# Encoder block with mLSTM, differential attention, gated merge and convolutional FFN

A Trainium2 kernel in Tile, and a series of changes to it. Each change is traced through the code, then its result is given.

The kernel normalises and transposes the input into hi and lo F32R tiles, then runs `mlstm`, `attention` and `merge_ffn` in turn, passing `ha_d`, `hb_d` and `sig_d` through DRAM tiles. Each projection uses `mm3`, three matmuls over hi and lo parts, accumulated in a PSUM tile that ScalarE or VectorE then empties. Most weights come in through `load_w`, which makes two granules; each takes one slot of `wraw` (two slots), `whi` and `wlo` (three slots each). Gate pieces, 32 in all and four to a weight group, are spread over the end of `mlstm` and over `attention`, mostly in its `filler`. The waits for data are derived from the tiles that instructions read and write; a tile takes its slot at its first write, in code order within its tag, and where all slots are taken only once an earlier tile has been released.

## The inputs

The reference program's inputs, by name, type and shape:

~~~text
x: float32 [1, 1024, 1024]
norm1: float32 [1, 1024]
w_in: float32 [1, 1024, 8208]
gate_bias: float32 [1, 16]
m_out_norm: float32 [1, 1024]
q_norm: float32 [1, 64]
k_norm: float32 [1, 64]
lam_q1: float32 [1, 64]
lam_k1: float32 [1, 64]
lam_q2: float32 [1, 64]
lam_k2: float32 [1, 64]
a_out_norm: float32 [1, 128]
p_a: float32 [1, 1024, 1024]
p_b: float32 [1, 1024, 1024]
w_o: float32 [1, 1024, 1024]
norm2: float32 [1, 1024]
w_up: float32 [1, 1024, 5632]
conv_w: float32 [1, 3, 1, 5632]
conv_b: float32 [1, 5632]
w_down: float32 [1, 2816, 1024]
~~~

## The kernel

This version passes the check below.

~~~python
from contextlib import ExitStack
import numpy as np
import concourse.bass as bass
import concourse.tile as tile
from concourse import mybir
from concourse.masks import make_identity
from concourse._compat import with_exitstack
F32 = mybir.dt.float32
F32R = mybir.dt.float32r
AF = mybir.ActivationFunctionType
ALU = mybir.AluOpType
AX = mybir.AxisListType
PSUM = bass.MemoryType.PSUM
DRAM = bass.MemoryType.DRAM
P = 128
S = 1024
D = 1024
KT = D // P
NB = S // P
MH, MQK, MV = 4, 128, 256
AH, DH, DV = 8, 64, 128
DFF = 2816
NFF = DFF // P
EPS = 1e-6
LAM_INIT = 0.2
O_MQ, O_MK, O_MV, O_MO, O_MG = 0, 512, 1024, 2048, 3072
O_AQ, O_AK, O_AV, O_GA, O_GB = 3088, 4112, 5136, 6160, 7184
NEG = -1.0e30
MG = 4
def bc(ap, shape):
    return ap.broadcast_to(shape)
class Kern:
    def __init__(self, nc, tc, ctx, I):
        self.nc, self.tc, self.I = nc, tc, I
        self.wp = ctx.enter_context(tc.tile_pool(name="wp", bufs=1))
        self.cp = ctx.enter_context(tc.tile_pool(name="cp", bufs=1))
        self.dr = ctx.enter_context(tc.tile_pool(name="dr", bufs=1, space=DRAM))
        self.n = 0
        self.gst, self.ng = {}, 0
    def nm(self, s):
        self.n += 1
        return f"{s}_{self.n}"
    def psum(self, ctx, small, nbig=2):
        self.nbig = nbig
        self.pp = ctx.enter_context(self.tc.tile_pool(name=self.nm("pp"), bufs=1, space=PSUM, reuse_waits="tile"))
        self.sm = small
    def big(self, dt=F32):
        return self.pp.tile([P, 1024], dt, tag="big", bufs=self.nbig, name=self.nm("big"))
    def small(self, dt=F32, tag="sm"):
        return self.pp.tile([P, 512], dt, tag=tag, bufs=self.sm[tag], name=self.nm(tag))
    def split(self, hi, lo, src, lo_eng=None):
        self.nc.scalar.copy(hi, src)
        (lo_eng or self.nc.vector).tensor_tensor(lo, src, hi.bitcast(F32), op=ALU.subtract)
    def wgran(self, loads, lo_eng=None):
        nc = self.nc
        raw = self.wp.tile([P, 1024], F32, tag="wraw", bufs=2, name=self.nm("wraw"))
        for view, src in loads:
            nc.sync.dma_start(view(raw), src)
        hi = self.wp.tile([P, 1024], F32R, tag="whi", bufs=3, name=self.nm("whi"))
        lo = self.wp.tile([P, 1024], F32R, tag="wlo", bufs=3, name=self.nm("wlo"))
        self.split(hi, lo, raw, lo_eng)
        return hi, lo
    def load_w(self, srcs, lo_eng=None):
        gr = []
        for g in range(2):
            loads, off = [], 0
            for s in srcs:
                n = s.shape[-1]
                loads.append((
                    lambda r, o=off, n=n: r.rearrange("p (k c) -> p k c", k=4)[:, :, o:o + n],
                    s[g * 512:(g + 1) * 512].rearrange("(k p) c -> p k c", p=P)))
                off += n
            hi, lo = self.wgran(loads, lo_eng)
            gr.append((hi.rearrange("p (k c) -> p k c", k=4), lo.rearrange("p (k c) -> p k c", k=4)))
        return lambda k: (gr[k // 4][0][:, k % 4], gr[k // 4][1][:, k % 4])
    def mm3(self, ps, a, b, start, stop):
        mm = self.nc.tensor.matmul
        mm(ps, a[0], b[0], start=start, stop=False)
        mm(ps, a[0], b[1], start=False, stop=False)
        mm(ps, a[1], b[0], start=False, stop=stop)
    def proj_cm(self, ps, w, c0, x, half):
        for _ in self.proj_cm_g(ps, w, c0, x, half):
            pass
    def proj_cm_g(self, ps, w, c0, x, half):
        t = slice(half * 512, half * 512 + 512)
        for k in range(KT):
            wh, wl = w(k)
            self.mm3(ps, (wh[:, c0:c0 + P], wl[:, c0:c0 + P]),
                     (x[0][k][:, t], x[1][k][:, t]), k == 0, k == KT - 1)
            if k % 2 == 1:
                yield
    def proj_tm(self, ps, w, x, blk):
        for _ in self.proj_tm_g(ps, w, x, blk):
            pass
    def proj_tm_g(self, ps, w, x, blk):
        t = slice(blk * P, blk * P + P)
        for k in range(KT):
            self.mm3(ps, (x[0][k][:, t], x[1][k][:, t]), w(k), k == 0, k == KT - 1)
            if k % 4 == 3:
                yield
    def gate_w(self, gg):
        if gg not in self.gst and gg < 8:
            off = (O_GA, O_GB)[gg // 4] + (gg % 4) * 256
            self.gst[gg] = self.load_w([self.I["w_in"][0][:, off:off + 256]], self.nc.gpsimd)
    def gates(self, count, pool, ahead=False):
        for _ in range(count):
            n = self.ng
            if n >= 32:
                return
            self.ng += 1
            m, half, gidx = (n // 2) % 8, n % 2, n // 16
            self.gate_w(n // 4)
            if ahead and n % 4 == 2:
                self.gate_w(n // 4 + 1)
            ps = self.small(tag="pj")
            yield from self.proj_cm_g(ps, self.gst[n // 4], (m % 2) * P, self.xn, half)
            tg = pool.tile([P, 512], F32, tag="tg", bufs=1, name=self.nm("tg"))
            self.nc.scalar.activation(tg, ps, AF.Tanh, scale=0.5)
            self.nc.sync.dma_start(self.sig_d[gidx][m * P:(m + 1) * P, half * 512:half * 512 + 512], tg)
def rstd_pow(K, out, ss, n, scr, width):
    K.nc.vector.tensor_scalar(scr, ss, 1.0 / n, EPS, op0=ALU.mult, op1=ALU.add)
    K.nc.gpsimd.tensor_tensor(out, scr, K.mhalf[:scr.shape[0], :width], op=ALU.pow)
def norm_transpose(K, xb, xT, gain, tmp, g4):
    nc = K.nc
    for half in range(2):
        xs = []
        for b4 in range(4):
            blk = half * 4 + b4
            x = xb(blk)
            ss = tmp.tile([P, 2], F32, tag="nss", bufs=8, name=K.nm("nss"))
            o = g4("nxs")
            nc.scalar.activation(o, x, AF.Square, accum_out=ss[:, 0:1])
            r = tmp.tile([P, 1], F32, tag="nr", bufs=8, name=K.nm("nr"))
            rstd_pow(K, r, ss[:, 0:1], D, ss[:, 1:2], 1)
            nc.vector.tensor_scalar(o, x, r, None, op0=ALU.mult)
            xs.append(o)
        for k in range(KT):
            ps = K.small()
            for b4 in range(4):
                nc.tensor.transpose(ps[:, b4 * P:(b4 + 1) * P], xs[b4][:, k * P:(k + 1) * P], K.ident)
            t = slice(half * 512, half * 512 + 512)
            nc.scalar.activation(xT[0][k][:, t], ps, AF.Copy, scale=gain[:, k:k + 1])
            nc.vector.scalar_tensor_tensor(xT[1][k][:, t], ps, gain[:, k:k + 1],
                                           xT[0][k][:, t].bitcast(F32), op0=ALU.mult, op1=ALU.subtract)
def mlstm(K, xn, gate_bias, ha_d):
    nc, tc, I = K.nc, K.tc, K.I
    w_in = I["w_in"][0]
    V, G, A, T = nc.vector, nc.gpsimd, nc.scalar, nc.tensor
    R = 36
    with tc.tile_pool(name="ml", bufs=1, reuse_waits="tile") as mp, ExitStack() as es:
        K.psum(es, {"pj": 2, "cr": 4}, 1)
        def row(tag="rA", bufs=None):
            return mp.tile([R, 1024], F32, tag="r4", bufs=9, name=K.nm("row"))
        def c8(name):
            return mp.tile([R, 8], F32, tag=name, name=name)
        mom = K.cp.tile([P, 8], F32, tag="mom", name="mom")
        nc.sync.dma_start(mom, I["m_out_norm"][0].rearrange("(k p) -> p k", p=P))
        V.tensor_scalar(mom, mom, 0.5, None, op0=ALU.mult)
        def project(h):
            wqk = K.load_w([w_in[:, O_MQ + h * 128:O_MQ + h * 128 + 128], w_in[:, O_MK + h * 128:O_MK + h * 128 + 128]])
            qT = mp.tile([P, 1024], F32, tag="qT", bufs=2, name=K.nm("qT"))
            kT = mp.tile([P, 1024], F32, tag="kT", bufs=1, name=K.nm("kT"))
            for dst, c0, sc in ((qT, 0, 1.0), (kT, 128, MQK ** -0.5)):
                for half in range(2):
                    ps = K.small(tag="pj")
                    K.proj_cm(ps, wqk, c0, xn, half)
                    A.activation(dst[:, half * 512:half * 512 + 512], ps, AF.Copy, scale=sc)
            kt = mp.tile([P, 8, P], F32, tag="kt", bufs=2, name=K.nm("kt"))
            for half in range(2):
                ps = K.small(tag="cr")
                for j in range(4):
                    c_ = half * 4 + j
                    T.transpose(ps[:, j * P:(j + 1) * P], kT[:, c_ * P:(c_ + 1) * P], K.ident)
                A.copy(kt[:, half * 4:half * 4 + 4, :].rearrange("p c d -> p (c d)"), ps)
            wv = K.load_w([w_in[:, O_MV + h * MV:O_MV + (h + 1) * MV]])
            va = mp.tile([P, 8, MV + 1], F32, tag="va", bufs=2, name=K.nm("va"))
            G.memset(va[:, :, MV:MV + 1], 1.0)
            for bp in range(4):
                ps = K.small(tag="pj")
                for j in range(2):
                    K.proj_tm(ps[:, j * MV:(j + 1) * MV], wv, xn, bp * 2 + j)
                A.copy(va[:, bp * 2:bp * 2 + 2, 0:MV], ps.rearrange("p (j v) -> p j v", j=2))
            return qT, kT, kt, va
        cur = project(0)
        graw = mp.tile([P, 8, 16], F32, tag="graw", name="graw")
        nc.sync.dma_start(graw, w_in[:, O_MG:O_MG + 16].rearrange("(k p) c -> p k c", p=P))
        gwh = K.wp.tile([P, 8, P], F32R, tag="whi", bufs=3, name="gwh")
        gwl = K.wp.tile([P, 8, P], F32R, tag="wlo", bufs=3, name="gwl")
        G.memset(gwh.bitcast(F32), 0.0)
        G.memset(gwl.bitcast(F32), 0.0)
        rb = mp.tile([R, 2], F32, tag="rb", name="rb")
        V.memset(rb, 0.0)
        for j, (src, dst) in enumerate(((0, 0), (8, 32), (4, 64), (12, 96))):
            A.copy(gwh[:, :, dst:dst + 4], graw[:, :, src:src + 4])
            V.tensor_tensor(gwl[:, :, dst:dst + 4], graw[:, :, src:src + 4],
                            gwh[:, :, dst:dst + 4].bitcast(F32), op=ALU.subtract)
            p0 = dst % 64
            nc.sync.dma_start(rb[p0:p0 + 4, j // 2:j // 2 + 1],
                              gate_bias[src:src + 4].rearrange("(p o) -> p o", o=1))
        gi, gf = row(), row()
        for half in range(2):
            ps = K.small(tag="pj")
            K.proj_cm(ps, lambda k: (gwh[:, k], gwl[:, k]), 0, xn, half)
            t = slice(half * 512, half * 512 + 512)
            A.activation(gi[:, t], ps[0:R], AF.Identity, bias=rb[:, 0:1])
            A.activation(gf[:, t], ps[64:64 + R], AF.Identity, bias=rb[:, 1:2])
        def ch(r):
            return r.rearrange("p (c l) -> p c l", l=P)
        FW, BW = slice(0, 4), slice(32, 36)
        rst, rneg = row(), row()
        G.memset(rst, 1.0)
        G.memset(rneg, 0.0)
        for rows, pos in ((FW, 0), (BW, P - 1)):
            G.memset(ch(rst)[rows, :, pos:pos + 1], 0.0)
            G.memset(ch(rneg)[rows, :, pos:pos + 1], NEG)
        e = row()
        A.activation(e, gf, AF.Abs)
        A.activation(e, e, AF.Exp, scale=-1.0)
        A.activation(e, e, AF.Ln, bias=1.0)
        V.scalar_tensor_tensor(gf, gf, 0.0, e, op0=ALU.min, op1=ALU.subtract)
        b, M = row(), row()
        G.memset(b, 0.0)
        G.memset(M, 0.0)
        g, me, mn, mpv, ml = c8("g8"), c8("me8"), c8("mn8"), c8("mp8"), c8("ml8")
        for t_ in (g, me, mn, mpv):
            G.memset(t_, 0.0)
        def scan(dst, a_, b_, rows, n, rev, op0, op1, init):
            s = slice(n - 1, None, -1) if rev else slice(0, n)
            V.tensor_tensor_scan(dst[rows, s], a_[rows, s], b_[rows, s], init, op0=op0, op1=op1)
        for rows, rev in ((FW, False), (BW, True)):
            scan(b, rst, gf, rows, 1024, rev, ALU.mult, ALU.add, 0.0)
        V.tensor_tensor(gi, gi, b, op=ALU.subtract)
        c = gi
        for rows, rev in ((FW, False), (BW, True)):
            scan(M, rneg, c, rows, 1024, rev, ALU.add, ALU.max, NEG)
        for rows, pos in ((FW, P - 1), (BW, 0)):
            V.tensor_copy(g[rows].rearrange("p (c o) -> p c o", o=1), ch(b)[rows, :, pos:pos + 1])
            V.tensor_copy(me[rows].rearrange("p (c o) -> p c o", o=1), ch(M)[rows, :, pos:pos + 1])
        V.tensor_tensor(ml, g, me, op=ALU.add)
        for rows, rev in ((FW, False), (BW, True)):
            scan(mn, g, ml, rows, 8, rev, ALU.add, ALU.max, 0.0)
        V.tensor_copy(mpv[FW, 1:8], mn[FW, 0:7])
        V.tensor_copy(mpv[BW, 0:7], mn[BW, 1:8])
        gm, a1 = c8("gm8"), c8("a18")
        V.tensor_tensor(gm, g, mn, op=ALU.subtract)
        V.tensor_tensor(a1, gm, mpv, op=ALU.add)
        A.activation(a1, a1, AF.Exp)
        def b8(t_):
            return bc(t_.rearrange("p (c o) -> p c o", o=1), [R, 8, P])
        nu = M
        V.tensor_tensor(ch(nu), ch(M), b8(mpv), op=ALU.max)
        u_d = K.dr.tile([R, 1024], F32, tag="u_d", name="u_d")
        iw_d = K.dr.tile([R, 1024], F32, tag="iw_d", name="iw_d")
        a1_d = K.dr.tile([R, 8], F32, tag="a1_d", name="a1_d")
        un, e2, iw, e1 = row(), row(), row(), row()
        A.mul(un, nu, -1.0)
        G.dma_start(u_d, un)
        G.dma_start(a1_d, a1)
        V.tensor_tensor(ch(iw), b8(mpv), ch(nu), op=ALU.subtract)
        A.activation(iw, iw, AF.Exp)
        G.dma_start(iw_d, iw)
        V.tensor_tensor(e2, b, nu, op=ALU.add)
        A.activation(e2, e2, AF.Exp, scale=-1.0)
        V.tensor_tensor(ch(e1), ch(c), b8(gm), op=ALU.add)
        A.activation(e1, e1, AF.Exp)
        cols = []
        for nme, r_ in (("cT", c), ("e1T", e1), ("e2T", e2)):
            ps = K.small(tag="cr")
            for j in range(8):
                T.transpose(ps[:, j * R:(j + 1) * R], r_[:, j * P:(j + 1) * P], K.ident[:R, :R])
            t_ = mp.tile([P, 8, R], F32, tag=nme, name=nme)
            A.copy(t_.rearrange("p c r -> p (c r)"), ps[:, :8 * R])
            cols.append(t_)
        cT, e1T, e2T = cols
        a1b = mp.tile([P, 2, 32], F32, tag="a1b", name="a1b")
        for d in range(2):
            src = a1_d[32 * d:32 * d + 4, :].rearrange("r c -> (r c)").rearrange("(o n) -> o n", o=1)
            G.dma_start(a1b[:, d, :], bc(src, [P, 32]))
        def ogate(h):
            wo = K.load_w([w_in[:, O_MO + h * MV:O_MO + (h + 1) * MV]])
            t1 = mp.tile([P, 2, 1024], F32, tag="t1", bufs=1, name=K.nm("t1"))
            for cb in range(2):
                for half in range(2):
                    ps = K.small(tag="pj")
                    K.proj_cm(ps, wo, cb * P, xn, half)
                    A.activation(t1[:, cb, half * 512:half * 512 + 512], ps, AF.Tanh, scale=0.5)
            return t1
        def core(h, qT, kT, kt, va):
            st = K.big()
            for j in range(8):
                t = slice(j * P, (j + 1) * P)
                T.matmul(st[:, t], kT[:, t], qT[:, t], start=True, stop=True)
            dirs = []
            for d in range(2):
                rr = 32 * d + h
                pm = mp.tile([P, 1024], F32, tag="r4", bufs=9, name=K.nm("pm"))
                G.dma_start(pm, bc(u_d[rr:rr + 1, :], [P, 1024]))
                for j in range(8):
                    t = slice(j * P, (j + 1) * P)
                    A.activation(pm[:, t], pm[:, t], AF.Exp, bias=cT[:, j, rr:rr + 1])
                sg = 1 if d == 0 else -1
                G.affine_select(ch(pm), ch(pm), pattern=[[0, 8], [sg, P]], compare_op=ALU.is_ge,
                                fill=0.0, base=0, channel_multiplier=-sg)
                V.tensor_tensor(pm, st, pm, op=ALU.mult)
                qs = mp.tile([P, 1024], F32, tag="r4", bufs=9, name=K.nm("qs"))
                G.dma_start(qs, bc(iw_d[rr:rr + 1, :], [P, 1024]))
                G.tensor_tensor(qs, qT, qs, op=ALU.mult)
                kw = mp.tile([P, 8, P], F32, tag="r4", bufs=9, name=K.nm("kw"))
                V.tensor_tensor(kw, kt, bc(e1T[:, :, rr:rr + 1], [P, 8, P]), op=ALU.mult)
                dirs.append([pm, qs, kw, None])
            hs = mp.tile([P, 8, MV], F32, tag="hs", bufs=1, name=K.nm("hs"))
            for i in range(8):
                for d in range(2):
                    rr = 32 * d + h
                    pm, qs, kw, C = dirs[d]
                    j = i if d == 0 else 7 - i
                    t = slice(j * P, (j + 1) * P)
                    nps = K.small(tag="cr")
                    T.matmul(nps[:, :MV + 1], pm[:, t], va[:, j, :], start=True, stop=i == 0)
                    if i > 0:
                        T.matmul(nps[:, :MV + 1], qs[:, t], C, start=False, stop=True)
                    if i < 7:
                        kv = K.small(tag="cr")
                        T.matmul(kv[:, :MV + 1], kw[:, j, :], va[:, j, :], start=True, stop=True)
                        Cn = mp.tile([P, MV + 1], F32, tag="C", bufs=4, name=K.nm("C"))
                        if i == 0:
                            V.tensor_copy(Cn, kv[:, :MV + 1])
                        else:
                            V.scalar_tensor_tensor(Cn, C, a1b[:, d, h * 8 + j:h * 8 + j + 1], kv[:, :MV + 1],
                                                   op0=ALU.mult, op1=ALU.add)
                        dirs[d][3] = Cn
                    dn = mp.tile([P, 2], F32, tag="dn", bufs=4, name=K.nm("dn"))
                    V.tensor_scalar(dn[:, 0:1], nps[:, MV:MV + 1], -1.0, e2T[:, j, rr:rr + 1], op0=ALU.mult, op1=ALU.max)
                    V.tensor_tensor(dn[:, 0:1], dn[:, 0:1], nps[:, MV:MV + 1], op=ALU.max)
                    V.reciprocal(dn[:, 1:2], dn[:, 0:1])
                    if i < 4:
                        A.activation(hs[:, j, :], nps[:, :MV], AF.Copy, scale=dn[:, 1:2])
                    else:
                        V.scalar_tensor_tensor(hs[:, j, :], nps[:, :MV], dn[:, 1:2], hs[:, j, :],
                                               op0=ALU.mult, op1=ALU.add)
            ss = mp.tile([P, 16], F32, tag="mss", bufs=2, name=K.nm("mss"))
            junk = mp.tile([P, MV], F32, tag="mjunk", bufs=1, name=K.nm("mjunk"))
            for j in range(8):
                A.activation(junk, hs[:, j, :], AF.Square, accum_out=ss[:, j:j + 1])
            r8 = mp.tile([P, 8], F32, tag="mr8", bufs=2, name=K.nm("mr8"))
            rstd_pow(K, r8, ss[:, 0:8], MV, ss[:, 8:16], 8)
            for j in range(8):
                V.tensor_scalar(hs[:, j, :], hs[:, j, :], r8[:, j:j + 1], None, op0=ALU.mult)
            return hs
        def finish(h, hs, t1):
            for cb in range(2):
                for half in range(2):
                    t = slice(half * 512, half * 512 + 512)
                    ps = K.small(tag="cr")
                    for j in range(4):
                        T.transpose(ps[:, j * P:(j + 1) * P], hs[:, half * 4 + j, cb * P:(cb + 1) * P], K.ident)
                    V.tensor_scalar(t1[:, cb, t], t1[:, cb, t], 1.0, mom[:, 2 * h + cb:2 * h + cb + 1],
                                    op0=ALU.add, op1=ALU.mult)
                    V.tensor_tensor(t1[:, cb, t], t1[:, cb, t], ps, op=ALU.mult)
                nc.sync.dma_start(ha_d[(2 * h + cb) * P:(2 * h + cb + 1) * P, :], t1[:, cb, :])
        for h in range(MH):
            hs = core(h, *cur)
            t1 = ogate(h)
            if h + 1 < MH:
                cur = project(h + 1)
            else:
                for _ in K.gates(MG, mp):
                    pass
            finish(h, hs, t1)
def attention(K, xn, hb_d):
    nc, tc, I = K.nc, K.tc, K.I
    w_in = I["w_in"][0]
    V, G, A, T = nc.vector, nc.gpsimd, nc.scalar, nc.tensor
    with tc.tile_pool(name="at", bufs=1, reuse_waits="tile") as ap, ExitStack() as es:
        K.psum(es, {"pj": 1, "po": 1, "pt": 2})
        aon = ap.tile([P, 1], F32, tag="aon", name="aon")
        nc.sync.dma_start(aon, I["a_out_norm"][0].rearrange("(p o) -> p o", o=1))
        V.tensor_scalar(aon, aon, 1.0 - LAM_INIT, None, op0=ALU.mult)
        lq = ap.tile([P, 4, DH], F32, tag="gq", name="lq")
        for j, nme in enumerate(("lam_q1", "lam_k1", "lam_q2", "lam_k2")):
            nc.sync.dma_start(lq[:, j, :], bc(I[nme], [P, DH]))
        lam = ap.tile([P, 4], F32, tag="lam", name="lam")
        for j in range(2):
            V.tensor_tensor(lq[:, 2 * j, :], lq[:, 2 * j, :], lq[:, 2 * j + 1, :], op=ALU.mult)
            V.tensor_reduce(lam[:, j:j + 1], lq[:, 2 * j, :], op=ALU.add, axis=AX.X)
        A.activation(lam[:, 0:2], lam[:, 0:2], AF.Exp)
        V.tensor_tensor(lam[:, 2:3], lam[:, 1:2], lam[:, 0:1], op=ALU.subtract)
        V.tensor_scalar(lam[:, 2:3], lam[:, 2:3], -LAM_INIT, None, op0=ALU.add)
        cos = ap.tile([P, 8, 32], F32, tag="cos", name="cos")
        sin = ap.tile([P, 8, 2, 32], F32, tag="sin", name="sin")
        nc.sync.dma_start(cos, I["rope_cos"].rearrange("(b p) f -> p b f", p=P))
        nc.sync.dma_start(sin, I["rope_sin"].rearrange("(b p) (h f) -> p b h f", p=P, h=2))
        gq = ap.tile([P, 2, 2, DH], F32, tag="gq", name="gq")
        for c_ in range(2):
            nc.sync.dma_start(gq[:, 0, c_, :], bc(I["q_norm"], [P, DH]))
            nc.sync.dma_start(gq[:, 1, c_, :], bc(I["k_norm"], [P, DH]))
        V.tensor_scalar(gq[:, 0], gq[:, 0], DH ** -0.5, None, op0=ALU.mult)
        class Obj:
            pass
        pend = []
        QD, TD = 3, 2
        def later(n, f):
            pend.append([n, f])
        def tick():
            for p in list(pend):
                p[0] -= 1
                if p[0] <= 0:
                    pend.remove(p)
                    p[1]()
        def flush():
            while pend:
                tick()
        def load_v(hp):
            o = Obj()
            o.w = K.load_w([w_in[:, O_AV + hp * 256:O_AV + hp * 256 + 256]], G)
            o.v = [(ap.tile([P, 8, DV], F32R, tag="vh", bufs=3, name=K.nm("vh")),
                    ap.tile([P, 8, DV], F32R, tag="vl", bufs=3, name=K.nm("vl"))) for _ in range(2)]
            return o
        def v_piece(o, bp):
            ps = K.small(tag="pj")
            for j in range(2):
                yield from K.proj_tm_g(ps[:, j * 256:(j + 1) * 256], o.w, xn, bp * 2 + j)
            p3 = ps.rearrange("p (j v) -> p j v", j=2)
            for hh in range(2):
                t = slice(bp * 2, bp * 2 + 2)
                K.split(o.v[hh][0][:, t, :], o.v[hh][1][:, t, :], p3[:, :, hh * DV:(hh + 1) * DV])
        def load_qk(h):
            o = Obj()
            o.w = K.load_w([w_in[:, O_AQ + h * 128:O_AQ + h * 128 + 128], w_in[:, O_AK + h * 128:O_AK + h * 128 + 128]], G)
            o.q, o.k, o.st = [], [], {}
            return o
        def qk_piece(o, bp):
            ps = K.small(tag="pj")
            for j in range(2):
                yield from K.proj_tm_g(ps[:, j * 256:(j + 1) * 256], o.w, xn, bp * 2 + j)
            raw = ap.tile([P, 512], F32, tag="raw", bufs=2, name=K.nm("raw"))
            A.copy(raw, ps)
            sq = ap.tile([P, 512], F32, tag="sq", bufs=1, name=K.nm("sq"))
            A.activation(sq, raw, AF.Square)
            G.tensor_tensor(raw.rearrange("p (b c) -> p b c", b=2), raw.rearrange("p (b c) -> p b c", b=2),
                            bc(gq.rearrange("p t c d -> p (t c d)").rearrange("p (o c) -> p o c", o=1), [P, 2, 256]),
                            op=ALU.mult)
            ss = ap.tile([P, 24], F32, tag="qss", bufs=2, name=K.nm("qss"))
            V.tensor_reduce(ss[:, 0:8], sq.rearrange("p (c d) -> p c d", d=DH), op=ALU.add, axis=AX.X)
            rstd_pow(K, ss[:, 16:24], ss[:, 0:8], DH, ss[:, 8:16], 8)
            later(QD, lambda: qk_rope(o, bp, raw, sq, ss))
        def qk_rope(o, bp, raw, sq, ss):
            r3 = raw.rearrange("p (c d) -> p c d", d=DH)
            V.tensor_tensor(r3, r3, bc(ss[:, 16:24].rearrange("p (c o) -> p c o", o=1), [P, 8, DH]), op=ALU.mult)
            m1 = ap.tile([P, 512], F32, tag="m1", bufs=1, name=K.nm("m1"))
            m2 = sq
            def v4(t_):
                return t_.rearrange("p (b g f) -> p b g f", b=2, g=8)
            def v5(t_):
                return t_.rearrange("p (b g h f) -> p b g h f", b=2, g=4, h=2)
            cb_ = cos[:, bp * 2:bp * 2 + 2].rearrange("p b (o f) -> p b o f", o=1)
            V.tensor_tensor(v4(m1), v4(raw), bc(cb_, [P, 2, 8, 32]), op=ALU.mult)
            for j in range(2):
                sb_ = sin[:, bp * 2 + j:bp * 2 + j + 1]
                G.tensor_tensor(v5(m2)[:, j], v5(raw)[:, j, :, ::-1, :], bc(sb_, [P, 4, 2, 32]), op=ALU.mult)
            V.tensor_tensor(m1, m1, m2, op=ALU.add)
            st = ap.tile([P, 2, 5, P], F32R, tag="st", bufs=2, name=K.nm("st"))
            x5 = m1.rearrange("p (b t c d) -> p b t c d", b=2, t=2, c=2)
            sg = st.rearrange("p b s (o d) -> p b (s o) d", d=DH)
            A.copy(sg[:, :, 0:4:3, :], x5[:, :, 0])
            V.tensor_tensor(sg[:, :, 1:3, :], x5[:, :, 0], sg[:, :, 0:4:3, :].bitcast(F32), op=ALU.subtract)
            for j in range(2):
                A.copy(sg[:, j, 4:8, :].rearrange("p (c o) d -> p c o d", o=2),
                       bc(x5[:, j, 1].rearrange("p c (o d) -> p c o d", o=1), [P, 2, 2, DH]))
            V.tensor_tensor(sg[:, :, 8:10, :], x5[:, :, 1], sg[:, :, 4:8:2, :].bitcast(F32), op=ALU.subtract)
            o.st[bp] = st
        def qk_turn(o, bp):
            if bp not in o.st:
                flush()
            st = o.st[bp]
            q_ = ap.tile([P, 2, 256], F32R, tag="qst", bufs=5, name=K.nm("qst"))
            if bp % 2 == 0:
                o.k.append(ap.tile([P, 3, 512], F32R, tag="kst", bufs=3, name=K.nm("kst")))
            ko = slice((bp % 2) * 256, (bp % 2) * 256 + 256)
            for s0, dst in ((0, q_[:, :, :]), (2, o.k[-1][:, 0:2, ko]), (4, o.k[-1][:, 2:3, ko])):
                n = 2 if s0 < 4 else 1
                pt = K.small(F32R, tag="pt")
                for s_ in range(n):
                    for j in range(2):
                        T.transpose(pt[:, s_ * 256 + j * P:s_ * 256 + (j + 1) * P], st[:, j, s0 + s_, :], K.identr)
                A.copy(dst, pt[:, :n * 256].rearrange("p (s t) -> p s t", s=n))
            o.q.append(q_)
        def soft(o, st, j):
            t = slice(j * P, (j + 1) * P)
            if j == 0:
                st.inv = ap.tile([P, 8], F32, tag="inv", bufs=3, name=K.nm("inv"))
            sm = ap.tile([P, 8], F32, tag="smx", bufs=3, name=K.nm("smx"))
            pt = []
            for c_ in range(2):
                sp = K.big()
                hr = slice(c_ * DH, c_ * DH + DH)
                for half in range(2):
                    out = sp[:, half * 512:half * 512 + 512]
                    T.matmul(out, o.q[st.qp][:, c_, t], o.k[half][:, c_, :], start=True, stop=False)
                    T.matmul(out, o.q[st.qp][hr, c_, t], o.k[half][hr, 2, :], start=False, stop=True)
                V.tensor_reduce(sm[:, c_:c_ + 1], sp, op=ALU.max, axis=AX.X, negate=True)
                p_ = ap.tile([P, 1024], F32, tag=f"p{c_}", bufs=3 - 2 * c_, name=K.nm("p"))
                A.activation(p_, sp, AF.Exp, bias=sm[:, c_:c_ + 1], accum_out=sm[:, 2 + c_:3 + c_])
                pt.append(p_)
            V.reciprocal(sm[:, 4:6], sm[:, 2:4])
            V.tensor_copy(st.inv[:, j:j + 1], sm[:, 4:5])
            V.scalar_tensor_tensor(sm[:, 6:7], sm[:, 5:6], lam[:, 2:3], sm[:, 2:3], op0=ALU.mult, op1=ALU.mult)
            V.scalar_tensor_tensor(pt[0], pt[1], sm[:, 6:7], pt[0], op0=ALU.mult, op1=ALU.add)
            st.w.append(pt[0])
        def step(h, qp):
            st = Obj()
            st.h, st.qp, st.w = h, qp, []
            st.inv = None
            return st
        po_t = K.small(tag="po")
        def av(st, hook):
            vh, vl = st.v
            n = (st.h * 4 + st.qp) % 2
            po = po_t[:, n * 256:n * 256 + 256]
            wT = []
            def turn(kp):
                pt = K.small(tag="pt")
                for kk in range(2):
                    for j in range(2):
                        kb = kp * 2 + kk
                        T.transpose(pt[:, kk * 256 + j * P:kk * 256 + (j + 1) * P], st.w[j][:, kb * P:(kb + 1) * P], K.ident)
                wh = ap.tile([P, 512], F32R, tag="wTh", bufs=3, name=K.nm("wTh"))
                wl = ap.tile([P, 512], F32R, tag="wTl", bufs=3, name=K.nm("wTl"))
                K.split(wh, wl, pt)
                wT.append((wh, wl))
            turn(0)
            turn(1)
            for kp in range(4):
                yield
                if kp < 2:
                    turn(kp + 2)
                if kp == 1 and hook:
                    hook()
                wh, wl = wT[kp]
                for kk in range(2):
                    kb = kp * 2 + kk
                    o = slice(kk * 256, kk * 256 + 256)
                    K.mm3(po, (vh[:, kb, :], vl[:, kb, :]), (wh[:, o], wl[:, o]), kb == 0, kb == 7)
            st.og = ap.tile([P, 256], F32, tag="og", bufs=2, name=K.nm("og"))
            st.osq = ap.tile([P, 256], F32, tag="osq", bufs=1, name=K.nm("osq"))
            A.activation(st.og, po, AF.Copy, scale=aon)
            A.activation(st.osq, po, AF.Square)
            st.po = po
        def tail1(st):
            po, inv = st.po, st.inv
            for j in range(2):
                T.matmul(po[:, j:j + 1], st.osq[:, j * P:(j + 1) * P], K.ones[:, 0:1], start=True, stop=True)
            V.tensor_tensor(inv[:, 2:4], inv[:, 0:2], inv[:, 0:2], op=ALU.mult)
            V.tensor_tensor(inv[:, 4:6], po[:, 0:2], inv[:, 2:4], op=ALU.mult)
            rstd_pow(K, inv[:, 2:4], inv[:, 4:6], DV, inv[:, 6:8], 2)
            later(TD, lambda: tail1b(st))
        def tail1b(st):
            inv = st.inv
            V.tensor_tensor(inv[:, 2:4], inv[:, 2:4], inv[:, 0:2], op=ALU.mult)
            st.dg = []
            for j in range(2):
                dg = ap.tile([P, P], F32, tag="dg", bufs=2, name=K.nm("dg"))
                V.tensor_scalar(dg, K.ident, inv[:, 2 + j:3 + j], None, op0=ALU.mult)
                st.dg.append(dg)
        def tail2(st):
            if not hasattr(st, "dg"):
                flush()
            po = st.po
            for j in range(2):
                T.matmul(po[:, j * P:(j + 1) * P], K.ones, st.dg[j], start=True, stop=True)
            V.tensor_tensor(st.og, st.og, po, op=ALU.mult)
            nc.sync.dma_start(hb_d[st.h * DV:(st.h + 1) * DV, st.qp * 256:st.qp * 256 + 256], st.og)
        def run(g):
            for _ in g:
                tick()
        def both(g1, g2):
            live = [g1, g2]
            while live:
                for g in list(live):
                    if next(g, live) is live:
                        live.remove(g)
                    elif g is g2:
                        tick()
        on = vn = None
        def is_v(h):
            return h % 2 == 1 and h + 1 < AH
        def filler(h, n):
            nonlocal on, vn
            if n == 1 and h + 1 < AH:
                on = load_qk(h + 1)
            if n == 5 and h + 1 < AH:
                if is_v(h + 1):
                    vn = load_v((h + 2) // 2)
                else:
                    K.gate_w(K.ng // 4)
            if 2 <= n < 6:
                if h + 1 == AH:
                    yield from K.gates(3, ap, True)
                else:
                    yield from qk_piece(on, n - 2)
                return
            hv, m = (h, n + 2) if n < 2 else (h + 1, n - 6)
            if is_v(hv):
                yield from v_piece(vn, m)
            else:
                yield from K.gates(3 if hv >= AH - 1 else 1, ap, hv >= AH - 1)
        o = load_qk(0)
        for bp in range(4):
            run(qk_piece(o, bp))
            if bp:
                qk_turn(o, bp - 1)
        vo = load_v(0)
        run(v_piece(vo, 0))
        qk_turn(o, 3)
        steps = [step(i // 4, i % 4) for i in range(AH * 4)]
        soft(o, steps[0], 0)
        for bp in range(1, 4):
            run(v_piece(vo, bp))
        run(K.gates(2, ap))
        soft(o, steps[0], 1)
        for i in range(AH * 4):
            h, qp = i // 4, i % 4
            cur = steps[i]
            nxt = steps[i + 1] if i + 1 < len(steps) else None
            cur.v = vo.v[h % 2]
            if qp < 3:
                soft(o, nxt, 0)
                if i:
                    tail2(steps[i - 1])
                both(av(cur, lambda: soft(o, nxt, 1)), filler(h, 2 * qp))
                if qp == 2 and on is not None:
                    qk_turn(on, 0)
                tail1(cur)
                run(filler(h, 2 * qp + 1))
                if qp == 2 and on is not None:
                    qk_turn(on, 1)
            else:
                tail2(steps[i - 1])
                both(av(cur, None), filler(h, 6))
                if on is not None:
                    qk_turn(on, 2)
                    qk_turn(on, 3)
                    soft(on, nxt, 0)
                tail1(cur)
                run(filler(h, 7))
                if on is not None:
                    soft(on, nxt, 1)
            if qp == 3:
                o, on = on, None
                if h % 2 == 1:
                    vo = vn
        tail2(steps[-1])
        run(K.gates(32, ap, True))
def merge_ffn(K, ha_d, hb_d, sig_d, out):
    nc, tc, I = K.nc, K.tc, K.I
    V, G, A, T = nc.vector, nc.gpsimd, nc.scalar, nc.tensor
    with tc.tile_pool(name="mf", bufs=1, reuse_waits="tile") as fp, ExitStack() as es:
        K.psum(es, {"sm": 4})
        def g4(name, dt=F32):
            return fp.tile([P, 1024], dt, tag="g4", bufs=43, name=K.nm(name))
        def h2(name):
            return [g4(name + "h", F32R) for _ in range(KT)], [g4(name + "l", F32R) for _ in range(KT)]
        def load_h(src, name):
            h = ([], [])
            for k in range(KT):
                raw = g4("hraw")
                G.dma_start(raw, src[k * P:(k + 1) * P, :])
                h[0].append(g4(name + "h", F32R))
                h[1].append(g4(name + "l", F32R))
                K.split(h[0][k], h[1][k], raw)
            return h
        ya = [None] * KT
        y = None
        for gidx, (src, pname) in enumerate(((ha_d, "p_a"), (hb_d, "p_b"))):
            hx = load_h(src, pname)
            if gidx == 1:
                y = h2("y")
            for cg in range(4):
                w = K.load_w([I[pname][0][:, cg * 256:cg * 256 + 256]])
                for cb in range(2):
                    m = cg * 2 + cb
                    tg = g4("tgl")
                    G.dma_start(tg, sig_d[gidx][m * P:(m + 1) * P, :])
                    if gidx == 0:
                        ya[m] = g4("ya")
                    for half in range(2):
                        t = slice(half * 512, half * 512 + 512)
                        ps = K.small()
                        K.proj_cm(ps, w, cb * P, hx, half)
                        if gidx == 0:
                            V.scalar_tensor_tensor(ya[m][:, t], tg[:, t], 1.0, ps, op0=ALU.add, op1=ALU.mult)
                        else:
                            V.scalar_tensor_tensor(tg[:, t], tg[:, t], 1.0, ps, op0=ALU.add, op1=ALU.mult)
                            V.tensor_tensor(tg[:, t], tg[:, t], ya[m][:, t], op=ALU.add)
                            K.split(y[0][m][:, t], y[1][m][:, t], tg[:, t])
        xv = I["x"][0]
        acc = []
        for blk in range(NB):
            a_ = g4("x1")
            nc.sync.dma_start(a_, xv[blk * P:(blk + 1) * P, :])
            acc.append(a_)
        for half in range(2):
            for cg in range(4):
                w = K.load_w([I["w_o"][0][:, cg * 256:cg * 256 + 256]])
                for bp in range(2):
                    ps = K.small()
                    for j in range(2):
                        K.proj_tm(ps[:, j * 256:(j + 1) * 256], w, y, half * 4 + bp * 2 + j)
                    for j in range(2):
                        a_ = acc[half * 4 + bp * 2 + j][:, cg * 256:cg * 256 + 256]
                        V.scalar_tensor_tensor(a_, ps[:, j * 256:(j + 1) * 256], 0.5, a_, op0=ALU.mult, op1=ALU.add)
        g2 = fp.tile([P, KT], F32, tag="g2", name="g2")
        nc.sync.dma_start(g2, I["norm2"][0].rearrange("(k p) -> p k", p=P))
        xn = h2("xn2")
        norm_transpose(K, lambda blk: acc[blk], xn, g2, fp, g4)
        ffn(K, fp, g4, acc, xn, out)
def ffn(K, fp, g4, acc, xn, out):
    nc, tc, I = K.nc, K.tc, K.I
    V, G, A, T = nc.vector, nc.gpsimd, nc.scalar, nc.tensor
    w_up, w_dn = I["w_up"][0], I["w_down"][0]
    cw = fp.tile([P, 3, 44], F32, tag="cw", name="cw")
    cb = fp.tile([P, 44], F32, tag="cb", name="cb")
    for t in range(3):
        nc.sync.dma_start(cw[:, t, :], I["conv_w"][0][t, 0].rearrange("(k p) -> p k", p=P))
    nc.sync.dma_start(cb, I["conv_b"][0].rearrange("(k p) -> p k", p=P))
    def conv(j, w, c0):
        u = K.big()
        for half in range(2):
            K.proj_cm(u[:, half * 512:half * 512 + 512], w, c0, xn, half)
        c = g4("cv")
        A.activation(c, u, AF.Identity, bias=cb[:, j:j + 1], scale=cw[:, 1, j:j + 1])
        V.scalar_tensor_tensor(c[:, 1:], u[:, :1023], cw[:, 0, j:j + 1], c[:, 1:], op0=ALU.mult, op1=ALU.add)
        V.scalar_tensor_tensor(c[:, :1023], u[:, 1:], cw[:, 2, j:j + 1], c[:, :1023], op0=ALU.mult, op1=ALU.add)
        return c
    def up(j):
        w = K.load_w([w_up[:, j * P:(j + 1) * P], w_up[:, DFF + j * P:DFF + (j + 1) * P]])
        g = conv(NFF + j, w, P)
        A.activation(g, g, AF.Gelu_apprx_tanh)
        a = conv(j, w, 0)
        V.tensor_tensor(a, a, g, op=ALU.mult)
        hh = g4("fhh", F32R)
        hl = g4("fhl", F32R)
        K.split(hh, hl, a)
        return hh, hl
    def down(j0, hs):
        ws = [K.wgran([(lambda r: r, w_dn[(j0 + i) * P:(j0 + i + 1) * P, :])]) for i in range(2)]
        last = j0 + 2 == NFF
        for blk in range(NB):
            t = slice(blk * P, (blk + 1) * P)
            for half in range(2):
                o = slice(half * 512, half * 512 + 512)
                ps = K.small()
                for i in range(2):
                    K.mm3(ps, (hs[i][0][:, t], hs[i][1][:, t]), (ws[i][0][:, o], ws[i][1][:, o]), i == 0, i == 1)
                V.tensor_tensor(acc[blk][:, o], acc[blk][:, o], ps, op=ALU.add)
            if last:
                nc.sync.dma_start(out[blk * P:(blk + 1) * P, :], acc[blk])
    prev = None
    for j in range(0, NFF, 2):
        hs = [up(j), up(j + 1)]
        if prev is not None:
            down(*prev)
        prev = (j, hs)
    down(*prev)
@with_exitstack
def encoder_block(ctx, tc, I, out):
    nc = tc.nc
    K = Kern(nc, tc, ctx, I)
    K.ident = K.cp.tile([P, P], F32, tag="ident", name="ident")
    make_identity(nc, K.ident)
    K.identr = K.cp.tile([P, P], F32R, tag="identr", name="identr")
    nc.scalar.copy(K.identr, K.ident)
    K.ones = K.cp.tile([P, P], F32, tag="ones", name="ones")
    nc.vector.memset(K.ones, 1.0)
    K.mhalf = K.cp.tile([P, 8], F32, tag="mhalf", name="mhalf")
    nc.vector.memset(K.mhalf, -0.5)
    g1 = K.cp.tile([P, KT], F32, tag="g1", name="g1")
    nc.sync.dma_start(g1, I["norm1"][0].rearrange("(k p) -> p k", p=P))
    ha_d = K.dr.tile([D, S], F32, tag="ha_d", name="ha_d")
    hb_d = K.dr.tile([D, S], F32, tag="hb_d", name="hb_d")
    sig_d = [K.dr.tile([D, S], F32, tag=f"sig{i}", name=f"sig{i}") for i in range(2)]
    xv = I["x"][0]
    stop = I.get("_stop")
    with tc.tile_pool(name="xp", bufs=1, reuse_waits="tile") as xp:
        K.sig_d = sig_d
        K.xn = xn = [[xp.tile([P, 1024], F32R, tag=f"xn{i}_{k}", name=f"xn{i}_{k}") for k in range(KT)] for i in range(2)]
        with tc.tile_pool(name="p0", bufs=1, reuse_waits="tile") as p0, ExitStack() as es:
            K.psum(es, {"sm": 4})
            def load_x(blk):
                t = p0.tile([P, 1024], F32, tag="x", bufs=8, name=K.nm("x"))
                nc.sync.dma_start(t, xv[blk * P:(blk + 1) * P, :])
                return t
            norm_transpose(K, load_x, xn, g1, p0, lambda n: p0.tile([P, 1024], F32, tag="nxs", bufs=8, name=K.nm(n)))
        mlstm(K, xn, I["gate_bias"][0], ha_d)
        if stop == "mlstm":
            nc.sync.dma_start(out, ha_d)
            return
        attention(K, xn, hb_d)
        if stop == "attn":
            nc.sync.dma_start(out, hb_d)
            return
    merge_ffn(K, ha_d, hb_d, sig_d, out)
_INS = ["x", "norm1", "w_in", "gate_bias", "m_out_norm", "q_norm", "k_norm", "lam_q1", "lam_k1", "lam_q2",
        "lam_k2", "a_out_norm", "p_a", "p_b", "w_o", "norm2", "w_up", "conv_w", "conv_b", "w_down"]
def rope_const():
    pos = np.arange(S, dtype=np.float32)
    inv = np.float32(10000.0) ** (-np.arange(0, DH, 2, dtype=np.float32) / np.float32(DH))
    ang = pos[:, None] * inv[None, :].astype(np.float32)
    cos, sin = np.cos(ang).astype(np.float32), np.sin(ang).astype(np.float32)
    return cos, np.ascontiguousarray(np.concatenate([-sin, sin], axis=1))
def kernel(**inputs):
    import concourse.bacc as _bacc
    from concourse.bass_utils import run_bass_kernel_spmd as _run
    nc = _bacc.Bacc("TRN2", target_bir_lowering=False, num_devices=1)
    arrays, I = {}, {}
    data = {n: np.ascontiguousarray(inputs[n]) for n in _INS}
    data["rope_cos"], data["rope_sin"] = rope_const()
    for name, a in data.items():
        arrays[f"in_{name}_dram"] = a
        I[name] = nc.dram_tensor(f"in_{name}_dram", a.shape, mybir.dt.from_np(a.dtype), kind="ExternalInput").ap()
    out = nc.dram_tensor("out_dram", (1, S, D), F32, kind="ExternalOutput").ap()
    with tile.TileContext(nc, schedule_with_timeline_sim=True) as tc:
        encoder_block(tc, I, out[0])
    r = _run(nc, [arrays], core_ids=[0])
    return r.results[0]["out_dram"]
~~~

## The check

Each version is built for the chip and then run in the instruction-level simulator with its race detector on. The run must end, and the outputs must be finite and agree with the reference within bounds. A version can fail by a data race (a PSUM bank conflict among them), a semaphore race, a deadlock, NaN or inf, wrong values, a read of memory that it has not written, or a refusal by the build. The simulator fills memory that was never written with NaN and refuses most reads of bytes that still belong to an earlier tile. Tile gives a tile its slot at its first write; tiles of one tag take their slots in the order in which the code first writes them, while other ready work may be reordered; a deadlock over slots is found when the kernel is built.

## Change 1, to the kernel above

~~~diff
--- before.py
+++ after.py
@@ -27,6 +27,7 @@
 O_AQ, O_AK, O_AV, O_GA, O_GB = 3088, 4112, 5136, 6160, 7184
 NEG = -1.0e30
 MG = 4
+LAST = (1, 1, 2, 1, 1, 1, 1, 2, 1, 1)
 def bc(ap, shape):
     return ap.broadcast_to(shape)
 class Kern:
@@ -416,8 +417,8 @@
             o.v = [(ap.tile([P, 8, DV], F32R, tag="vh", bufs=3, name=K.nm("vh")),
                     ap.tile([P, 8, DV], F32R, tag="vl", bufs=3, name=K.nm("vl"))) for _ in range(2)]
             return o
-        def v_piece(o, bp):
-            ps = K.small(tag="pj")
+        def v_piece(o, bp, tag="pj"):
+            ps = K.small(tag=tag)
             for j in range(2):
                 yield from K.proj_tm_g(ps[:, j * 256:(j + 1) * 256], o.w, xn, bp * 2 + j)
             p3 = ps.rearrange("p (j v) -> p j v", j=2)
@@ -429,8 +430,8 @@
             o.w = K.load_w([w_in[:, O_AQ + h * 128:O_AQ + h * 128 + 128], w_in[:, O_AK + h * 128:O_AK + h * 128 + 128]], G)
             o.q, o.k, o.st = [], [], {}
             return o
-        def qk_piece(o, bp):
-            ps = K.small(tag="pj")
+        def qk_piece(o, bp, tag="pj"):
+            ps = K.small(tag=tag)
             for j in range(2):
                 yield from K.proj_tm_g(ps[:, j * 256:(j + 1) * 256], o.w, xn, bp * 2 + j)
             raw = ap.tile([P, 512], F32, tag="raw", bufs=2, name=K.nm("raw"))
@@ -512,7 +513,6 @@
             st.h, st.qp, st.w = h, qp, []
             st.inv = None
             return st
-        po_t = K.small(tag="po")
         def av(st, hook):
             vh, vl = st.v
             n = (st.h * 4 + st.qp) % 2
@@ -593,29 +593,30 @@
                     vn = load_v((h + 2) // 2)
                 else:
                     K.gate_w(K.ng // 4)
-            if 2 <= n < 6:
-                if h + 1 == AH:
-                    yield from K.gates(3, ap, True)
-                else:
-                    yield from qk_piece(on, n - 2)
+            if 2 <= n < 6 and h + 1 < AH:
+                yield from qk_piece(on, n - 2)
                 return
-            hv, m = (h, n + 2) if n < 2 else (h + 1, n - 6)
+            hv, m = (h, n + 2) if n < 6 else (h + 1, n - 6)
             if is_v(hv):
                 yield from v_piece(vn, m)
+            elif hv < AH - 1:
+                yield from K.gates(1, ap)
             else:
-                yield from K.gates(3 if hv >= AH - 1 else 1, ap, hv >= AH - 1)
+                yield from K.gates(LAST[m], ap, True)
         o = load_qk(0)
+        alt = ("pj", "po")
         for bp in range(4):
-            run(qk_piece(o, bp))
+            run(qk_piece(o, bp, alt[bp % 2]))
             if bp:
                 qk_turn(o, bp - 1)
         vo = load_v(0)
-        run(v_piece(vo, 0))
+        run(v_piece(vo, 0, "pj"))
         qk_turn(o, 3)
         steps = [step(i // 4, i % 4) for i in range(AH * 4)]
         soft(o, steps[0], 0)
         for bp in range(1, 4):
-            run(v_piece(vo, bp))
+            run(v_piece(vo, bp, alt[bp % 2]))
+        po_t = K.small(tag="po")
         run(K.gates(2, ap))
         soft(o, steps[0], 1)
         for i in range(AH * 4):
@@ -656,25 +657,26 @@
     V, G, A, T = nc.vector, nc.gpsimd, nc.scalar, nc.tensor
     with tc.tile_pool(name="mf", bufs=1, reuse_waits="tile") as fp, ExitStack() as es:
         K.psum(es, {"sm": 4})
-        def g4(name, dt=F32):
-            return fp.tile([P, 1024], dt, tag="g4", bufs=43, name=K.nm(name))
-        def h2(name):
-            return [g4(name + "h", F32R) for _ in range(KT)], [g4(name + "l", F32R) for _ in range(KT)]
-        def load_h(src, name):
+        bufs = {"wk": 3, "A": 16, "B": 16, "acc": 8}
+        def g4(name, dt=F32, tag="A"):
+            return fp.tile([P, 1024], dt, tag=tag, bufs=bufs[tag], name=K.nm(name))
+        def h2(name, tag):
+            return [g4(name + "h", F32R, tag) for _ in range(KT)], [g4(name + "l", F32R, tag) for _ in range(KT)]
+        def load_h(src, name, tag):
             h = ([], [])
             for k in range(KT):
-                raw = g4("hraw")
-                G.dma_start(raw, src[k * P:(k + 1) * P, :])
-                h[0].append(g4(name + "h", F32R))
-                h[1].append(g4(name + "l", F32R))
+                raw = g4("hraw", tag="acc" if tag == "A" else "wk")
+                (nc.sync if tag == "A" else G).dma_start(raw, src[k * P:(k + 1) * P, :])
+                h[0].append(g4(name + "h", F32R, tag))
+                h[1].append(g4(name + "l", F32R, tag))
                 K.split(h[0][k], h[1][k], raw)
             return h
         ya = [None] * KT
         y = None
         for gidx, (src, pname) in enumerate(((ha_d, "p_a"), (hb_d, "p_b"))):
-            hx = load_h(src, pname)
+            hx = load_h(src, pname, "AB"[gidx])
             if gidx == 1:
-                y = h2("y")
+                y = h2("y", "A")
             for cg in range(4):
                 w = K.load_w([I[pname][0][:, cg * 256:cg * 256 + 256]])
                 for cb in range(2):
@@ -696,7 +698,7 @@
         xv = I["x"][0]
         acc = []
         for blk in range(NB):
-            a_ = g4("x1")
+            a_ = g4("x1", tag="acc")
             nc.sync.dma_start(a_, xv[blk * P:(blk + 1) * P, :])
             acc.append(a_)
         for half in range(2):
@@ -711,7 +713,7 @@
                         V.scalar_tensor_tensor(a_, ps[:, j * 256:(j + 1) * 256], 0.5, a_, op0=ALU.mult, op1=ALU.add)
         g2 = fp.tile([P, KT], F32, tag="g2", name="g2")
         nc.sync.dma_start(g2, I["norm2"][0].rearrange("(k p) -> p k", p=P))
-        xn = h2("xn2")
+        xn = h2("xn2", "B")
         norm_transpose(K, lambda blk: acc[blk], xn, g2, fp, g4)
         ffn(K, fp, g4, acc, xn, out)
 def ffn(K, fp, g4, acc, xn, out):
~~~

The change alternates early attention projections between PSUM tags `pj` and `po`, allocates `po_t` later, respreads the gates through `LAST`, and divides the `g4` ring into `wk`, `A`, `B` and `acc`. Two things are to be checked: whether `po_t` is first written only after the projections in `po` are evacuated, and whether every `A` tile, `tgl` and `ya` included, finds a slot beside `hx`.

`K.psum(es, {"pj": 1, "po": 1, "pt": 2})` gives `po` one slot. Its tiles in code order are those of `qk_piece` at `bp` 1 and 3, of `v_piece` at `bp` 1 and 3, and then `po_t`, whose first write is a matmul in `av`. Each projection is emptied by `A.copy(raw, ps)` or by the two `K.split` calls, so `po_t` follows the last evacuation. This place holds.

In `merge_ffn`, `load_h` with `"AB"[gidx]` first writes eight hi and eight lo tiles in `A`, which has 16 slots. All are taken, and every projection up to m = 7 reads them. `tg = g4("tgl")` defaults to `A`, so its DMA waits for `hx`. `ya[m]` is in `A` too, but `tgl` is written first and stops first.

The evacuation of each `ps` reads `tg`. The two halves of m = 0 and m = 1 fill the four `sm` slots, and none is emptied. The matmuls of m = 2 get no `sm` slot, `hx` never has its last read, and none of its 16 slots reaches `tgl`: a deadlock.

Verdict: it deadlocks.

Result: the version deadlocked.

~~~text
DeadlockException: Deadlock detected!
Tile tgl_1964_12263 (needed by I-12264, InstDMACopy from kernel.py::685) is waiting for a slot of tag 'A' of pool 'mf' (bufs=16); all of that tag's slots are held by p_ah_1935_12205, p_ah_1938_12211, p_ah_1941_12217, p_ah_1944_12223, p_ah_1947_12229, p_ah_1950_12235, p_ah_1953_12241, p_ah_1956_12247, p_al_1936_12206, p_al_1939_12212, p_al_1942_12218, p_al_1945_12224, p_al_1948_12230, p_al_1951_12236, p_al_1954_12242, p_al_1957_12248.
Tile sm_1980_12388 (needed by I-12389, InstMatmult from kernel.py::79) is waiting for a slot of tag 'sm' of pool 'pp_1933' (bufs=4); all of that tag's slots are held by sm_1966_12266, sm_1967_12292, sm_1970_12321, sm_1971_12347.
[cut]
~~~

## Change 2, to the kernel above

~~~diff
--- before.py
+++ after.py
@@ -42,7 +42,7 @@
         return f"{s}_{self.n}"
     def psum(self, ctx, small, nbig=2):
         self.nbig = nbig
-        self.pp = ctx.enter_context(self.tc.tile_pool(name=self.nm("pp"), bufs=1, space=PSUM, reuse_waits="tile"))
+        self.pp = ctx.enter_context(self.tc.tile_pool(name=self.nm("pp"), bufs=1, space=PSUM))
         self.sm = small
     def big(self, dt=F32):
         return self.pp.tile([P, 1024], dt, tag="big", bufs=self.nbig, name=self.nm("big"))
@@ -147,7 +147,7 @@
     w_in = I["w_in"][0]
     V, G, A, T = nc.vector, nc.gpsimd, nc.scalar, nc.tensor
     R = 36
-    with tc.tile_pool(name="ml", bufs=1, reuse_waits="tile") as mp, ExitStack() as es:
+    with tc.tile_pool(name="ml", bufs=1) as mp, ExitStack() as es:
         K.psum(es, {"pj": 2, "cr": 4}, 1)
         def row(tag="rA", bufs=None):
             return mp.tile([R, 1024], F32, tag="r4", bufs=9, name=K.nm("row"))
@@ -371,7 +371,7 @@
     nc, tc, I = K.nc, K.tc, K.I
     w_in = I["w_in"][0]
     V, G, A, T = nc.vector, nc.gpsimd, nc.scalar, nc.tensor
-    with tc.tile_pool(name="at", bufs=1, reuse_waits="tile") as ap, ExitStack() as es:
+    with tc.tile_pool(name="at", bufs=1) as ap, ExitStack() as es:
         K.psum(es, {"pj": 1, "po": 1, "pt": 2})
         aon = ap.tile([P, 1], F32, tag="aon", name="aon")
         nc.sync.dma_start(aon, I["a_out_norm"][0].rearrange("(p o) -> p o", o=1))
@@ -651,22 +651,21 @@
                     vo = vn
         tail2(steps[-1])
         run(K.gates(32, ap, True))
+        print("free at", tile.free_sbuf_bytes_per_partition(tc))
 def merge_ffn(K, ha_d, hb_d, sig_d, out):
     nc, tc, I = K.nc, K.tc, K.I
     V, G, A, T = nc.vector, nc.gpsimd, nc.scalar, nc.tensor
-    with tc.tile_pool(name="mf", bufs=1, reuse_waits="tile") as fp, ExitStack() as es:
+    with tc.tile_pool(name="mf", bufs=1) as fp, ExitStack() as es:
         K.psum(es, {"sm": 4})
         def g4(name, dt=F32):
             return fp.tile([P, 1024], dt, tag="g4", bufs=43, name=K.nm(name))
         def h2(name):
             return [g4(name + "h", F32R) for _ in range(KT)], [g4(name + "l", F32R) for _ in range(KT)]
         def load_h(src, name):
-            h = ([], [])
+            h = h2(name)
             for k in range(KT):
                 raw = g4("hraw")
-                G.dma_start(raw, src[k * P:(k + 1) * P, :])
-                h[0].append(g4(name + "h", F32R))
-                h[1].append(g4(name + "l", F32R))
+                nc.sync.dma_start(raw, src[k * P:(k + 1) * P, :])
                 K.split(h[0][k], h[1][k], raw)
             return h
         ya = [None] * KT
@@ -680,7 +679,7 @@
                 for cb in range(2):
                     m = cg * 2 + cb
                     tg = g4("tgl")
-                    G.dma_start(tg, sig_d[gidx][m * P:(m + 1) * P, :])
+                    nc.sync.dma_start(tg, sig_d[gidx][m * P:(m + 1) * P, :])
                     if gidx == 0:
                         ya[m] = g4("ya")
                     for half in range(2):
@@ -781,10 +780,10 @@
     sig_d = [K.dr.tile([D, S], F32, tag=f"sig{i}", name=f"sig{i}") for i in range(2)]
     xv = I["x"][0]
     stop = I.get("_stop")
-    with tc.tile_pool(name="xp", bufs=1, reuse_waits="tile") as xp:
+    with tc.tile_pool(name="xp", bufs=1) as xp:
         K.sig_d = sig_d
         K.xn = xn = [[xp.tile([P, 1024], F32R, tag=f"xn{i}_{k}", name=f"xn{i}_{k}") for k in range(KT)] for i in range(2)]
-        with tc.tile_pool(name="p0", bufs=1, reuse_waits="tile") as p0, ExitStack() as es:
+        with tc.tile_pool(name="p0", bufs=1) as p0, ExitStack() as es:
             K.psum(es, {"sm": 4})
             def load_x(blk):
                 t = p0.tile([P, 1024], F32, tag="x", bufs=8, name=K.nm("x"))
@@ -819,7 +818,7 @@
         arrays[f"in_{name}_dram"] = a
         I[name] = nc.dram_tensor(f"in_{name}_dram", a.shape, mybir.dt.from_np(a.dtype), kind="ExternalInput").ap()
     out = nc.dram_tensor("out_dram", (1, S, D), F32, kind="ExternalOutput").ap()
-    with tile.TileContext(nc, schedule_with_timeline_sim=True) as tc:
+    with tile.TileContext(nc) as tc:
         encoder_block(tc, I, out[0])
     r = _run(nc, [arrays], core_ids=[0])
     return r.results[0]["out_dram"]
~~~

The change drops `reuse_waits="tile"` and `schedule_with_timeline_sim=True`, prints free SBUF, moves the `hraw` and `tgl` loads to `nc.sync`, and makes `load_h` call `h2`. Two things are to be checked: whether every reused SBUF and PSUM slot still waits for its earlier tile's accesses, and whether `load_h`'s first writes and the `nc.sync` loads can always obtain `g4` slots in order.

`tile_pool(name="wp", bufs=1)` already opens in the form the other pools now take. There a tile's release depends on all its accessors, and the next tile in the slot waits for that release. A `hraw` tile is read by ScalarE's copy and VectorE's subtract in `split`, so both are waited for; an `sm` tile is released after its evacuation. Without `schedule_with_timeline_sim=True` ready work may change order, but these dependencies stay. The printed byte count feeds no tile.

`h2(name)` makes 16 `tile()` calls and writes nothing, so first writes remain raw, hi, lo for each k. Of 43 `g4` slots, `p_a`, `ya` and `p_b` hold at most 16 + 8 + 16 = 40, leaving three for `hraw` and `tgl`. Later, `p_b`, `y` and `x1` hold 40. `ffn` needs 24 for `xn2` and `acc` plus 12. Each release comes from work earlier in code that needs no later tile.

The `nc.sync` loads read DRAM tiles. The Trainium skill's DMA page says a shared queue does not order them after the writes; the tile dependency waits for the writer's completion.

Verdict: it passes the check.

Result: the version passed the check.

## Change 3, to the kernel above

~~~diff
--- before.py
+++ after.py
@@ -27,6 +27,7 @@
 O_AQ, O_AK, O_AV, O_GA, O_GB = 3088, 4112, 5136, 6160, 7184
 NEG = -1.0e30
 MG = 4
+LAST = (1, 1, 2, 1, 1, 1, 1, 2, 1, 1)
 def bc(ap, shape):
     return ap.broadcast_to(shape)
 class Kern:
@@ -416,8 +417,8 @@
             o.v = [(ap.tile([P, 8, DV], F32R, tag="vh", bufs=3, name=K.nm("vh")),
                     ap.tile([P, 8, DV], F32R, tag="vl", bufs=3, name=K.nm("vl"))) for _ in range(2)]
             return o
-        def v_piece(o, bp):
-            ps = K.small(tag="pj")
+        def v_piece(o, bp, tag="pj"):
+            ps = K.small(tag=tag)
             for j in range(2):
                 yield from K.proj_tm_g(ps[:, j * 256:(j + 1) * 256], o.w, xn, bp * 2 + j)
             p3 = ps.rearrange("p (j v) -> p j v", j=2)
@@ -429,8 +430,8 @@
             o.w = K.load_w([w_in[:, O_AQ + h * 128:O_AQ + h * 128 + 128], w_in[:, O_AK + h * 128:O_AK + h * 128 + 128]], G)
             o.q, o.k, o.st = [], [], {}
             return o
-        def qk_piece(o, bp):
-            ps = K.small(tag="pj")
+        def qk_piece(o, bp, tag="pj"):
+            ps = K.small(tag=tag)
             for j in range(2):
                 yield from K.proj_tm_g(ps[:, j * 256:(j + 1) * 256], o.w, xn, bp * 2 + j)
             raw = ap.tile([P, 512], F32, tag="raw", bufs=2, name=K.nm("raw"))
@@ -512,7 +513,6 @@
             st.h, st.qp, st.w = h, qp, []
             st.inv = None
             return st
-        po_t = K.small(tag="po")
         def av(st, hook):
             vh, vl = st.v
             n = (st.h * 4 + st.qp) % 2
@@ -593,29 +593,30 @@
                     vn = load_v((h + 2) // 2)
                 else:
                     K.gate_w(K.ng // 4)
-            if 2 <= n < 6:
-                if h + 1 == AH:
-                    yield from K.gates(3, ap, True)
-                else:
-                    yield from qk_piece(on, n - 2)
+            if 2 <= n < 6 and h + 1 < AH:
+                yield from qk_piece(on, n - 2)
                 return
-            hv, m = (h, n + 2) if n < 2 else (h + 1, n - 6)
+            hv, m = (h, n + 2) if n < 6 else (h + 1, n - 6)
             if is_v(hv):
                 yield from v_piece(vn, m)
+            elif hv < AH - 1:
+                yield from K.gates(1, ap)
             else:
-                yield from K.gates(3 if hv >= AH - 1 else 1, ap, hv >= AH - 1)
+                yield from K.gates(LAST[m], ap, True)
         o = load_qk(0)
+        alt = ("pj", "po")
         for bp in range(4):
-            run(qk_piece(o, bp))
+            run(qk_piece(o, bp, alt[bp % 2]))
             if bp:
                 qk_turn(o, bp - 1)
         vo = load_v(0)
-        run(v_piece(vo, 0))
+        run(v_piece(vo, 0, "pj"))
         qk_turn(o, 3)
         steps = [step(i // 4, i % 4) for i in range(AH * 4)]
         soft(o, steps[0], 0)
         for bp in range(1, 4):
-            run(v_piece(vo, bp))
+            run(v_piece(vo, bp, alt[bp % 2]))
+        po_t = K.small(tag="po")
         run(K.gates(2, ap))
         soft(o, steps[0], 1)
         for i in range(AH * 4):
@@ -656,33 +657,34 @@
     V, G, A, T = nc.vector, nc.gpsimd, nc.scalar, nc.tensor
     with tc.tile_pool(name="mf", bufs=1, reuse_waits="tile") as fp, ExitStack() as es:
         K.psum(es, {"sm": 4})
-        def g4(name, dt=F32):
-            return fp.tile([P, 1024], dt, tag="g4", bufs=43, name=K.nm(name))
-        def h2(name):
-            return [g4(name + "h", F32R) for _ in range(KT)], [g4(name + "l", F32R) for _ in range(KT)]
-        def load_h(src, name):
+        bufs = {"wk": 3, "A": 16, "B": 16, "acc": 8}
+        def g4(name, dt=F32, tag="A"):
+            return fp.tile([P, 1024], dt, tag=tag, bufs=bufs[tag], name=K.nm(name))
+        def h2(name, tag):
+            return [g4(name + "h", F32R, tag) for _ in range(KT)], [g4(name + "l", F32R, tag) for _ in range(KT)]
+        def load_h(src, name, tag):
             h = ([], [])
             for k in range(KT):
-                raw = g4("hraw")
-                G.dma_start(raw, src[k * P:(k + 1) * P, :])
-                h[0].append(g4(name + "h", F32R))
-                h[1].append(g4(name + "l", F32R))
+                raw = g4("hraw", tag="acc" if tag == "A" else "wk")
+                (nc.sync if tag == "A" else G).dma_start(raw, src[k * P:(k + 1) * P, :])
+                h[0].append(g4(name + "h", F32R, tag))
+                h[1].append(g4(name + "l", F32R, tag))
                 K.split(h[0][k], h[1][k], raw)
             return h
         ya = [None] * KT
         y = None
         for gidx, (src, pname) in enumerate(((ha_d, "p_a"), (hb_d, "p_b"))):
-            hx = load_h(src, pname)
+            hx = load_h(src, pname, "AB"[gidx])
             if gidx == 1:
-                y = h2("y")
+                y = h2("y", "A")
             for cg in range(4):
                 w = K.load_w([I[pname][0][:, cg * 256:cg * 256 + 256]])
                 for cb in range(2):
                     m = cg * 2 + cb
-                    tg = g4("tgl")
+                    tg = g4("tgl", tag="wk")
                     G.dma_start(tg, sig_d[gidx][m * P:(m + 1) * P, :])
                     if gidx == 0:
-                        ya[m] = g4("ya")
+                        ya[m] = g4("ya", tag="acc")
                     for half in range(2):
                         t = slice(half * 512, half * 512 + 512)
                         ps = K.small()
@@ -696,7 +698,7 @@
         xv = I["x"][0]
         acc = []
         for blk in range(NB):
-            a_ = g4("x1")
+            a_ = g4("x1", tag="acc")
             nc.sync.dma_start(a_, xv[blk * P:(blk + 1) * P, :])
             acc.append(a_)
         for half in range(2):
@@ -711,7 +713,7 @@
                         V.scalar_tensor_tensor(a_, ps[:, j * 256:(j + 1) * 256], 0.5, a_, op0=ALU.mult, op1=ALU.add)
         g2 = fp.tile([P, KT], F32, tag="g2", name="g2")
         nc.sync.dma_start(g2, I["norm2"][0].rearrange("(k p) -> p k", p=P))
-        xn = h2("xn2")
+        xn = h2("xn2", "B")
         norm_transpose(K, lambda blk: acc[blk], xn, g2, fp, g4)
         ffn(K, fp, g4, acc, xn, out)
 def ffn(K, fp, g4, acc, xn, out):
~~~

The change alternates early projections between `pj` and `po`, allocates `po_t` later, respreads the gates through `LAST`, and divides `g4` into four tags, with `tgl` in `wk` and `ya` in `acc`. Two things are to be checked: whether each of `wk`, `A`, `B` and `acc` has enough slots for its simultaneously live tiles, and whether `filler` still issues every projection piece and gate before its result is needed.

`bufs` gives `wk` 3, `A` 16, `B` 16 and `acc` 8. For `p_a`, `hx` fills `A`; the eight `hraw` tiles in `acc` are freed by `split` before `ya` takes those slots, and `tgl` passes through `wk`. For `p_b`, `hx` fills `B`, with `hraw` and `tgl` in `wk`; `y` takes `A` after the last `p_a` projection, which needs nothing later. `x1` follows `ya` in `acc`, `xn2` follows `hx` in `B`, and `nxs` follows `y` in `A`. In `ffn`, `A` holds four earlier `fhh` and `fhl` tiles plus two calls of `up` at four each: 12 of 16.

`ng` is 6 after `run(K.gates(2, ap))` and reaches 20 by head 6, n = 1. `LAST` then adds 1 + 1 in head 6, 2 + 1 + 1 + 1 + 1 + 2 in head 7 for n = 0 to 5, and 1 + 1 for n = 6 and 7: 32, all before `merge_ffn`. The `qk` pieces stand at n = 2 to 5, and `qk_turn(on, 3)` follows n = 6. The `v` pieces stand at n = 6, 7, 0, 1, before `vo = vn`. `po_t` is first written in `av`, after the last projection in `po` is emptied.

Verdict: it passes the check.

Result: the version passed the check.

## Change 4, on top of change 2

~~~diff
--- before.py
+++ after.py
@@ -364,7 +364,7 @@
             if h + 1 < MH:
                 cur = project(h + 1)
             else:
-                for _ in K.gates(MG, mp):
+                for _ in K.gates(MG, mp, True):
                     pass
             finish(h, hs, t1)
 def attention(K, xn, hb_d):
~~~

The change passes `True` for `ahead` to `K.gates` in `mlstm`, so that the next gate weight group is loaded during the last head's gate pieces. Two things are to be checked: whether the `whi` and `wlo` slots that `gst[1]` occupies can be freed when `load_qk(0)` needs them, and whether the later `gate_w` and `gates` calls in `attention` use that group correctly.

With `ahead` true, piece 2 meets `if ahead and n % 4 == 2:` and calls `gate_w(1)`. Its first granule takes the third `whi` slot; its second takes one that `gst[0]` gives up at piece 3. `MG` is 4, so none of pieces 4 to 7 runs in `mlstm`, and `gst[1]` enters `attention` with two of three `whi` slots and two of three `wlo` slots, wholly unread.

`load_qk(0)` needs two of each. Its first granule gets the last `whi` slot; its second waits for `gst[1]`. `qk_piece(o, 0)` writes k = 0 to 3 into the only `pj` slot and stops at k = 4, which reads the second granule. Pieces 4 and 5 stand in `run(K.gates(2, ap))`, behind the `pj` tiles of four `qk` and four `v` pieces, and first writes within a tag keep code order. They cannot start, so `gst[1]` is never released and the second granule never gets a slot.

Later use would be right: `gate_w(1)` finds its key in `gst` and loads nothing again, and pieces 4 to 7 index `gst[1]`. The build stops earlier, in the deadlock over `whi` and `pj`.

Verdict: it deadlocks.

Result: the version deadlocked.

~~~text
DeadlockException: Deadlock detected!
Tile whi_541_3620 (needed by I-3622, InstTensorCopy from kernel.py::52) is waiting for a slot of tag 'whi' of pool 'wp' (bufs=3); all of that tag's slots are held by whi_522_3479, whi_525_3485, whi_538_3613.
Tile pj_547_3682 (needed by I-3683, InstMatmult from kernel.py::78) is waiting for a slot of tag 'pj' of pool 'pp_535' (bufs=1); all of that tag's slots are held by pj_543_3624.
Tile wraw_582_3951 (needed by I-3952, InstDMACopy from kernel.py::58) is waiting for a slot of tag 'wraw' of pool 'wp' (bufs=2); all of that tag's slots are held by wraw_540_3617, wraw_579_3945.
If the tiles on a line above must be live at the same time, raise bufs= for their tag or give some of them another tag.
  line 821, in kernel: with tile.TileContext(nc) as tc:
~~~
